# A change to a kernel

A Trainium2 kernel in Tile. Each change is traced through the code before it is run; then its result is given, and at the end why.

## The inputs

From the reference program:

~~~python
D_MODEL = 1024
BATCH = 1
SEQ = 2048
DEPTH = 1
N_MIXERS = 2
EPS = 1e-6
GLA_HEADS = 4
GLA_DK = D_MODEL // 2 // GLA_HEADS
GLA_DV = D_MODEL // GLA_HEADS
GLA_GATE_RANK = 16
GLA_GATE_TAU = 16.0
GLA_CHUNK = 64
GLA_IN = 2 * GLA_HEADS * GLA_DK + GLA_HEADS * GLA_DV + GLA_GATE_RANK + GLA_HEADS * GLA_DV
MLA_HEADS = 8
MLA_NOPE = 128
MLA_ROPE = 64
MLA_V = D_MODEL // MLA_HEADS
MLA_Q_LORA = D_MODEL // 4
MLA_KV_LORA = D_MODEL // 8
MLA_IN = MLA_Q_LORA + MLA_KV_LORA + MLA_ROPE
MLA_SCALE = (MLA_NOPE + MLA_ROPE) ** -0.5
ROPE_THETA = 10000.0
Q_BLOCK = 128
MOE_GROUPS = 8
MOE_PER_GROUP = 8
MOE_EXPERTS = MOE_GROUPS * MOE_PER_GROUP
MOE_TOPK = 2
MOE_FF = D_MODEL // 4
MOE_BLOCK = 128
kernel_name = 'hybrid_gla_mla_hier_moe'
_drawn_inputs = setup_inputs
def setup_inputs(seed: int = 0) -> dict:
    key = jax.random.key(seed)
    ks = jax.random.split(key, 24)
    f32 = jnp.float32
    n_gla = (DEPTH + N_MIXERS - 1) // N_MIXERS
    n_mla = DEPTH // N_MIXERS
    def nrm(k, shape, fan_in):
        return jax.random.normal(k, shape, f32) * (fan_in ** -0.5)
    def gain(k, shape):
        return 1.0 + 0.1 * jax.random.normal(k, shape, f32)
    x = jax.random.normal(ks[0], (BATCH, SEQ, D_MODEL), f32)
    offsets = jax.random.randint(ks[1], (BATCH, 1), 0, 4096, dtype=jnp.int32)
    positions = offsets + jnp.arange(SEQ, dtype=jnp.int32)[None, :]
    return {
        'x': x,
        'positions': positions,
        'attn_norm': gain(ks[2], (DEPTH, D_MODEL)),
        'ffn_norm': gain(ks[3], (DEPTH, D_MODEL)),
        'final_norm': gain(ks[4], (D_MODEL,)),
        'gla_w_in': nrm(ks[5], (n_gla, D_MODEL, GLA_IN), D_MODEL),
        'gla_w_gate': nrm(ks[6], (n_gla, GLA_GATE_RANK, GLA_HEADS * GLA_DK), GLA_GATE_RANK),
        'gla_b_gate': 0.1 * jax.random.normal(ks[7], (n_gla, GLA_HEADS * GLA_DK), f32),
        'gla_out_norm': gain(ks[8], (n_gla, GLA_DV)),
        'gla_w_o': nrm(ks[9], (n_gla, GLA_HEADS * GLA_DV, D_MODEL), GLA_HEADS * GLA_DV),
        'mla_w_in': nrm(ks[10], (n_mla, D_MODEL, MLA_IN), D_MODEL),
        'mla_q_norm': gain(ks[11], (n_mla, MLA_Q_LORA)),
        'mla_w_uq': nrm(ks[12], (n_mla, MLA_Q_LORA, MLA_HEADS, MLA_NOPE + MLA_ROPE), MLA_Q_LORA),
        'mla_kv_norm': gain(ks[13], (n_mla, MLA_KV_LORA)),
        'mla_w_uk': nrm(ks[14], (n_mla, MLA_KV_LORA, MLA_HEADS, MLA_NOPE), MLA_KV_LORA),
        'mla_w_uv': nrm(ks[15], (n_mla, MLA_KV_LORA, MLA_HEADS, MLA_V), MLA_KV_LORA),
        'mla_w_o': nrm(ks[16], (n_mla, MLA_HEADS * MLA_V, D_MODEL), MLA_HEADS * MLA_V),
        'moe_w_group': nrm(ks[17], (DEPTH, D_MODEL, MOE_GROUPS), D_MODEL),
        'moe_w_expert': nrm(ks[18], (DEPTH, D_MODEL, MOE_EXPERTS), D_MODEL),
        'moe_w1': nrm(ks[19], (DEPTH, MOE_EXPERTS, D_MODEL, MOE_FF), D_MODEL),
        'moe_w3': nrm(ks[20], (DEPTH, MOE_EXPERTS, D_MODEL, MOE_FF), D_MODEL),
        'moe_w2': nrm(ks[21], (DEPTH, MOE_EXPERTS, MOE_FF, D_MODEL), MOE_FF),
    }
def setup_inputs(seed=0):
    import zlib
    import numpy as np
    out = dict(_drawn_inputs(seed))
    spreads = {}
    factors = {}
    for name, (base, spread) in spreads.items():
        noise = np.random.default_rng([zlib.crc32(name.encode()), seed]).standard_normal(out[name].shape)
        drawn = base * np.exp(spread * noise) if base else spread * noise
        out[name] = __import__('jax').numpy.asarray(drawn.astype(out[name].dtype))
    for name, factor in factors.items():
        out[name] = (out[name] * factor).astype(out[name].dtype)
    return out
~~~

## The kernel

This version passes the check below. Parts that the changes do not touch are left out, as marked.

~~~python
# ... lines 1 to 3 stand in the diff
import concourse.tile as tile
from concourse import mybir
from concourse._compat import with_exitstack
from concourse.masks import make_identity
F32 = mybir.dt.float32
F32R = mybir.dt.float32r
BF16 = mybir.dt.bfloat16
I32 = mybir.dt.int32
U32 = mybir.dt.uint32
AF = mybir.ActivationFunctionType
OP = mybir.AluOpType
PSUM = bass.MemoryType.PSUM
DRAM = bass.MemoryType.DRAM
S = 2048
D = 1024
NT = S // 128
NK = D // 128
H = 4
DK = 128
DV = 256
RANK = 16
# ... lines 25 to 28 left out
BLK = 512
NB = S // BLK
E = 64
FF = 256
GR = 8
BIG = 1.0e30
NBIG = 31
SPARE = 6
CAP = 96
# ... lines 38 to 41 left out
def split(nc, hi, lo, src, scale=None):
    if scale is None:
        nc.scalar.activation(hi, src, AF.Copy)
        nc.vector.tensor_tensor(lo, src, hi.bitcast(F32), op=OP.subtract)
    else:
        nc.scalar.activation(hi, src, AF.Copy, scale=scale)
        nc.vector.scalar_tensor_tensor(lo, src, scale, hi.bitcast(F32), op0=OP.mult, op1=OP.subtract)
# ... lines 49 to 52 left out
def rsqrt_mean(nc, pool, ssq, n, width, tag):
    v = pool.tile([128, width], F32, name=tag + "v")
    nc.vector.tensor_scalar(v, ssq, 1.0 / n, EPS, op0=OP.mult, op1=OP.add)
    y = pool.tile([128, width], F32, name=tag + "y")
    nc.scalar.activation(y, v, AF.Ln)
    nc.scalar.activation(y, y, AF.Exp, scale=-0.5)
    t = pool.tile([128, width], F32, name=tag + "t")
    nc.vector.tensor_tensor(t, y, y, op=OP.mult)
    nc.vector.tensor_tensor(t, t, v, op=OP.mult)
    nc.vector.tensor_scalar(t, t, -0.5, 1.5, op0=OP.mult, op1=OP.add)
    nc.vector.tensor_tensor(y, y, t, op=OP.mult)
# ... lines 64 to 70 stand in the diff
        wk = ctx.enter_context(tc.tile_pool(name="g_wk", bufs=1, side="right", reuse_waits="tile"))
        vp = ctx.enter_context(tc.tile_pool(name="g_vp", bufs=5, side="right", reuse_waits="tile"))
        sm = ctx.enter_context(tc.tile_pool(name="g_sm", bufs=2, side="right", reuse_waits="tile"))
        ps = ctx.enter_context(tc.tile_pool(name="g_ps", bufs=1, space=PSUM, reuse_waits="tile"))
        ident = c["ident"]
        g_attn = one.tile([128, NK], F32, name="g_attn")
        nc.scalar.dma_start(g_attn, a["attn_norm"].rearrange("(k p) -> p k", p=128), allow_slow_non_contiguous=True)
        WQ, WV, HT = {}, {}, {}
        def raw_wqk(h, j):
            r = big_tile(big, F32)
            nc.sync.dma_start(r, a["w_qk"][h, :, j * D:(j + 1) * D])
            return r
        def raw_wvr(h, j):
            r = big_tile(big, F32)
            nc.sync.dma_start(r, a["w_vr"][h, :, j * D:(j + 1) * D])
            return r
        def split_w(raw, first, width, store, h):
            hi, lo = big_tile(big), big_tile(big)
            for i in range(D // width):
                sl = slice(i * width, (i + 1) * width)
                split(nc, hi[:, sl], lo[:, sl], raw[:, sl], g_attn[:, first + i:first + i + 1])
                store[h, first + i] = (hi[:, sl], lo[:, sl])
# ... lines 93 to 104 left out
        def load_x(h, b, j):
            hi, lo = big_tile(big), big_tile(big)
            nc.sync.dma_start(hi.bitcast(F32), s["hT"][b, j, 0])
            nc.sync.dma_start(lo.bitcast(F32), s["hT"][b, j, 1])
            HT[h, b, j] = (hi, lo)
        rx = {}
        for j in range(2):
# ... lines 112 to 114 left out
            split_w(rw, 4 * j, 256, WQ, 0)
            split_x(0, 2 * j, rx[2 * j])
            split_x(0, 2 * j + 1, rx[2 * j + 1])
        rv = [raw_wvr(0, j) for j in range(4)]
        onorm = one.tile([128, 2], F32, name="onorm")
        nc.gpsimd.dma_start(onorm, a["out_norm"].rearrange("(k p) -> p k", p=128), allow_slow_non_contiguous=True)
        wg = one.tile([128, H * DK], F32, name="wg")
        nc.gpsimd.memset(wg, 0.0)
        nc.gpsimd.dma_start(wg[0:RANK, :], a["w_gate"])
        nc.gpsimd.dma_start(wg[32:32 + RANK, :], a["w_gate"])
        nc.gpsimd.dma_start(wg[64:65, :], a["b_gate"])
        aT = one.tile([128, S], F32, name="aT")
        nc.gpsimd.memset(aT, 0.0)
        nc.gpsimd.memset(aT[64:65, :], 1.0)
        wa_raw = one.tile([128, NK, RANK], F32, name="wa_raw")
        nc.gpsimd.dma_start(wa_raw, a["w_a"].rearrange("(k p) r -> p k r", p=128))
        wa = one.tile([128, NK, 48], F32R, name="wa")
# ... lines 132 to 164 stand in the diff
            r = rsqrt_mean(nc, sm, ssq, D, 4, "xr")
            sl = slice(4 * b, 4 * b + 4)
            nc.vector.tensor_copy(rs[:, sl], r)
            nc.vector.tensor_tensor(rs2[:, sl], r, r, op=OP.mult)
            nc.vector.tensor_scalar(rsh[:, sl], r, 0.5, None, op0=OP.mult)
        def proj_a(b):
            bc = ps.tile([128, BLK], F32, name="misc", bufs=2)
            for t in range(4):
                dg = sm.tile([128, 128], F32, name="dg")
                nc.vector.tensor_scalar(dg, ident, rs[:, 4 * b + t:4 * b + t + 1], None, op0=OP.mult)
                nc.tensor.matmul(bc[:, t * 128:(t + 1) * 128], c["ones"], dg, start=True, stop=True)
            p = ps.tile([128, BLK], F32, name="misc", bufs=2)
            for k in range(NK):
                hi, lo = xk(0, b, k)
                nc.tensor.matmul(p[0:48, :], wa[:, k, :], hi, start=(k == 0), stop=False)
                nc.tensor.matmul(p[0:48, :], wa2[:, k, :], lo, start=False, stop=(k == NK - 1))
            bs = wk.tile([128, BLK], F32, name="gt_t")
            nc.scalar.activation(bs[0:48, :], bc[0:48, :], AF.Copy)
            nc.vector.tensor_tensor(aT[0:48, b * BLK:(b + 1) * BLK], p[0:48, :], bs[0:48, :], op=OP.mult)
        def xk(h, b, k):
            hi, lo = HT[h, b, k // 2]
            sl = slice(k % 2 * BLK, (k % 2 + 1) * BLK)
            return hi[:, sl], lo[:, sl]
        Q, K, V, GT, G = {}, {}, {}, {}, {}
        def proj_qk(n, which):
            h, b = divmod(n, NB)
            p = {w: ps.tile([128, BLK], F32, name="pq" if w == 0 else "pk") for w in which}
            for k in range(NK):
                for w in which:
                    o = slice(w * DK, (w + 1) * DK)
                    hi, lo = WQ[h, k]
                    mm3(nc, p[w], (hi[:, o], lo[:, o]), xk(h, b, k), k == 0, k == NK - 1)
            for w in which:
                (Q, K)[w][n] = p[w]
        PV = {}
        def proj_vr(n, t):
            proj_vr_mm(n, t)
            proj_vr_out(n, t)
        def proj_vr_mm(n, t):
            h, b = divmod(n, NB)
            p = ps.tile([128, 512], F32, name="pvr", bufs=2)
            sl = slice(t * 128, (t + 1) * 128)
# ... lines 207 to 210 left out
        def proj_vr_out(n, t):
            h, b = divmod(n, NB)
            p = PV[n, t]
            col = slice(4 * b + t, 4 * b + t + 1)
            v = vp.tile([128, 2, DV], F32R, name="v")
            split(nc, v[:, 0, :], v[:, 1, :], p[:, :DV], rs2[:, col])
            V[n, t] = v
            g = vp.tile([128, DV], F32, name="gt")
            nc.scalar.activation(g, p[:, DV:], AF.Tanh, scale=rsh[:, col])
            nc.vector.scalar_tensor_tensor(g, g, 1.0, p[:, DV:], op0=OP.add, op1=OP.mult)
            GT[n, t] = g
        NC = BLK // CH
        NP = BLK // 128
        def gates(n):
            h, b = divmod(n, NB)
            z = ps.tile([128, BLK], F32, name="misc", bufs=2)
            nc.tensor.matmul(z, wg[:, h * DK:(h + 1) * DK], aT[:, b * BLK:(b + 1) * BLK], start=True, stop=True)
            t = wk.tile([128, BLK], F32, name="gt_t")
            nc.scalar.preload_act_table_set(LN_EXP)
            nc.scalar.activation(t, z, AF.Abs)
            nc.scalar.activation(t, t, AF.Exp, scale=-1.0)
            nc.scalar.activation(t, t, AF.Ln, bias=1.0)
            nc.vector.scalar_tensor_tensor(t, z, 0.0, t, op0=OP.min, op1=OP.subtract)
            g = wk.tile([128, BLK], F32, name="gt_g")
            nc.vector.tensor_tensor_scan(g, reset, t, 0.0, OP.mult, OP.add)
            G[n] = (t, g)
        def decays(n):
# ... lines 238 to 240 left out
            qA = wk.tile([128, BLK], F32, name="qA")
# ... lines 242 to 256 left out
        def products(n):
# ... lines 258 to 275 left out
        KS, AT, ST, OG, SSQ = {}, {}, {}, {}, {}
        def chunk1(n, p):
            qA, kA, qX, kX, qI, dec2 = G[n]
            m = ps.tile([128, BLK], F32, name="misc", bufs=2)
            sl = slice(p * 128, (p + 1) * 128)
            nc.tensor.transpose(m[:, 128:256], kX[:, p, 0:2, :].rearrange("p c i -> p (c i)"), ident)
            nc.tensor.matmul(m[:, 0:128], kA[:, sl], qA[:, sl], start=True, stop=True)
            nc.tensor.matmul(m[0:CH, CH:128], kX[:, p, 2, :], qX[:, p, 2, :], start=True, stop=True)
            ks = sm.tile([128, 2, 128], F32R, name="ks")
            split(nc, ks[:, 0, :], ks[:, 1, :], m[:, 128:256])
            KS[n, p] = ks
            f = ATs[(n * 4 + p) % 2]
            nc.vector.copy_predicated(f, upto, m[:, 0:128])
            at = sm.tile([128, 2, 128], F32R, name="at")
            split(nc, at[:, 0, :], at[:, 1, :], f)
            AT[n, p] = at
        def chunk2(n, p):
# ... lines 293 to 295 left out
            at, ks, v = AT[n, p], KS[n, p], V[n, p]
# ... lines 297 to 317 left out
            nc.vector.tensor_tensor(og, po, GT[n, p], op=OP.mult)
            OG[n, p] = og
        def epi_a(n):
            b = n % NB
            sl = slice(4 * b, 4 * b + 4)
            w = sm.tile([128, 4], F32, name="orw")
            nc.vector.tensor_tensor(w, SSQ[n], rs2[:, sl], op=OP.mult)
            r = rsqrt_mean(nc, sm, w, DV, 4, "or")
            nc.vector.scalar_tensor_tensor(w, r, 0.5, rs2[:, sl], op0=OP.mult, op1=OP.mult)
            for p in range(4):
                nc.vector.tensor_scalar(OG[n, p], OG[n, p], w[:, p:p + 1], None, op0=OP.mult)
        def epi_b(n):
            h, b = divmod(n, NB)
            hi, lo = big_tile(big), big_tile(big)
            for half in range(2):
                m = ps.tile([128, BLK], F32, name="misc", bufs=2)
                for p in range(4):
                    nc.tensor.transpose(m[:, p * 128:(p + 1) * 128], OG[n, p][:, half * 128:(half + 1) * 128], ident)
                sl = slice(half * BLK, (half + 1) * BLK)
                split(nc, hi[:, sl], lo[:, sl], m, onorm[:, half:half + 1])
# ... lines 338 to 397 stand in the diff
                load_x(h1, b1, 0)
# ... lines 399 to 450 stand in the diff
        nc.gpsimd.iota(iota, pattern=[[1, E]], base=0, channel_multiplier=0, allow_small_or_imprecise_dtypes=True)
        diff = one.tile([128, 128], F32, name="rdiff")
        nc.gpsimd.iota(diff, pattern=[[1, 128]], base=0, channel_multiplier=-1, allow_small_or_imprecise_dtypes=True)
        before = one.tile([128, 128], BF16, name="before")
        nc.vector.tensor_scalar(before, diff, 0.0, None, op0=OP.is_gt)
        ones = one.tile([128, 128], BF16, name="onesb")
        nc.vector.memset(ones, 1.0)
        seen = one.tile([128, E], BF16, name="seen")
        nc.vector.memset(seen, 0.0)
        ent = one.tile([128, NT, 2, 2], I32, name="ent")
        nc.gpsimd.iota(ent[:, :, :, 0], pattern=[[256, NT], [1, 2]], base=0, channel_multiplier=2)
        spacer = one.tile([1, 1], F32, name="spacer")
# ... lines 463 to 498 stand in the diff
            pl = ps.tile([128, GR + E], F32, name="pl")
# ... lines 500 to 506 stand in the diff
            gi = sm.tile([128, 8], U32, name="gi")
            nc.vector.max(mx[:, 0, :], lg[:, 0:GR])
            nc.vector.max_index(gi, mx[:, 0, :], lg[:, 0:GR])
            gif = sm.tile([128, 1], F32, name="gif")
            nc.vector.tensor_copy(gif, gi[:, 0:1])
            pen = sm.tile([128, GR], F32, name="pen")
            nc.vector.tensor_scalar(pen, iota[:, :GR], gif, None, op0=OP.is_equal)
            nc.vector.tensor_scalar(pen, pen, 2 * BIG, -BIG, op0=OP.mult, op1=OP.add)
            le = sm.tile([128, E], F32, name="le")
            nc.vector.tensor_tensor(le.rearrange("p (g e) -> p g e", g=GR),
                                    lg[:, GR:].rearrange("p (g e) -> p g e", g=GR),
# ... lines 518 to 523 stand in the diff
            oh = sm.tile([128, 2, E], BF16, name="oh")
            for i in range(2):
# ... lines 526 to 540 stand in the diff
            pos = sm.tile([128, 2], F32, name="pos")
            pj = sm.tile([128, E], F32, name="pj")
            for i in range(2):
                nc.vector.scalar_tensor_tensor(pj, pr, 1.0, oh[:, i, :], op0=OP.mult, op1=OP.mult,
                                               accum_out=pos[:, i:i + 1])
# ... lines 546 to 558 stand in the diff
                    out=s["table"], out_offset=bass.IndirectOffsetOnAxis(ap=addr[:, i:i + 1], axis=0),
                    in_=ent[:, t, i, :], in_offset=None)
# ... lines 561 to 590 stand in the diff
class Experts:
    def __init__(self, tc, a, big):
        self.nc, self.a, self.big = tc.nc, a, big
        self.raw, self.w = {}, {}
        order = []
        for e in range(E + 1):
            order += [(e, 0), (e, 1), (e - 1, 4), (e - 1, 5), (e, 2), (e, 3)]
        self.order = [x for x in order if 0 <= x[0] < E]
        self.fetched = self.done = self.live = 0
    def tile(self, dtype=F32R):
        self.live += 1
        assert self.live <= NBIG
# ... lines 603 to 614 stand in the diff
            if self.done < len(self.order):
                x = self.order[self.done]
                self.done += 1
                hi, lo = self.tile(), self.tile()
                split(self.nc, hi, lo, self.raw.pop(x))
                self.free(1)
                self.w[x] = (hi, lo)
def phase_moe(tc, c, a, s, big, ex, plan):
    nc = tc.nc
    with ExitStack() as ctx:
        one = ctx.enter_context(tc.tile_pool(name="m_one", bufs=1, side="right", reuse_waits="tile"))
        wk = ctx.enter_context(tc.tile_pool(name="m_wk", bufs=2, side="right", reuse_waits="tile"))
        ps = ctx.enter_context(tc.tile_pool(name="m_ps", bufs=1, space=PSUM, reuse_waits="tile"))
        ident = c["ident"]
# ... lines 629 to 642 left out
        def xtrans(e):
            hi, lo = ex.tile(), ex.tile()
            for i in range(2):
# ... lines 646 to 649 left out
                sl = slice(i * 512, (i + 1) * 512)
# ... lines 651 to 654 left out
        def up(e, k0, k1):
# ... lines 656 to 658 left out
            for k in range(k0, k1):
                sl = slice(k * 128, k * 128 + CAP)
# ... lines 661 to 672 left out
        def htrans(e):
# ... lines 674 to 676 left out
            ht = wk.tile([128, 2, 2, 128], F32R, name="ht", bufs=1)
            split(nc, ht[:, 0, :, 0:CAP], ht[:, 1, :, 0:CAP], p[:, :, 0:CAP])
            HT[e] = ht
        def down_mm(e, k):
            if k == 0:
                PD[e] = [ps.tile([128, 512], F32, name="pd", bufs=2) for _ in range(2)]
            ht, w = HT[e], ex.w[e, 4 + k]
            for i in range(2):
                ws = slice(i * 512, (i + 1) * 512)
                mm3(nc, PD[e][i][0:CAP, :], (ht[:, 0, k, 0:CAP], ht[:, 1, k, 0:CAP]), (w[0][:, ws], w[1][:, ws]), k == 0, k == 1)
            ex.free(2)
        def down(e):
            y = ex.tile(F32)
            for i in range(2):
                nc.scalar.activation(y[0:CAP, i * 512:(i + 1) * 512], PD[e][i][0:CAP, :], AF.Copy,
                                     scale=tab[:, e, 1:2].bitcast(F32))
            nc.gpsimd.memset(spacer, 0.0)
            st = nc.gpsimd.indirect_dma_start(
                out=s["Y"], out_offset=bass.IndirectOffsetOnAxis(ap=aid[:, e:e + 1], axis=0),
                in_=y[0:CAP, :], in_offset=None, bounds_check=2 * S - 1, oob_is_err=False)
            for o in scat:
# ... lines 698 to 707 stand in the diff
            if live:
                up(e, 0, 2)
                ex.ahead()
            if e:
                htrans(e - 1)
            if live:
                up(e, 2, 4)
                ex.ahead()
            if e:
                down_mm(e - 1, 0)
                ex.ahead()
                down_mm(e - 1, 1)
                down(e - 1)
                ex.ahead()
# ... lines 722 to 725 left out
            ex.fetch(SPARE)
            if live:
# ... lines 728 to 736 left out
def plan_more(tc, s, one):
# ... lines 738 to 743 left out
    on = one.tile([128, E], F32, name="on")
# ... lines 745 to 753 left out
    nc.vector.scalar_tensor_tensor(junk, past, 1.0, on, op0=OP.mult, op1=OP.mult, accum_out=acc[:, 0:1])
    nc.vector.scalar_tensor_tensor(junk, past, 1.0, more, op0=OP.mult, op1=OP.mult, accum_out=acc[:, 1:2])
    todo = one.tile([128, 2], I32, name="todo")
# ... lines 757 to 764 left out
def phase_more(tc, c, a, s):
    nc = tc.nc
    with ExitStack() as ctx:
        one = ctx.enter_context(tc.tile_pool(name="o_one", bufs=1))
        ps = ctx.enter_context(tc.tile_pool(name="o_ps", bufs=1, space=PSUM))
        ident = c["ident"]
# ... lines 771 to 815 left out
def phase_tail(tc, c, a, s, x1s):
    nc = tc.nc
    GRP = 4
    with ExitStack() as ctx:
        one = ctx.enter_context(tc.tile_pool(name="t_one", bufs=1))
        wk = ctx.enter_context(tc.tile_pool(name="t_wk", bufs=14))
        sm = ctx.enter_context(tc.tile_pool(name="t_sm", bufs=2))
# ... lines 823 to 829 left out
        def add(t):
            y, x = YY[t], x1s[:, t, :]
            nc.vector.tensor_tensor(y[:, 0, :], y[:, 0, :], y[:, 1, :], op=OP.add)
            nc.vector.tensor_tensor(x, x, y[:, 0, :], op=OP.add)
            if t % GRP == 0:
                SS[t // GRP] = sm.tile([128, GRP], F32, name="ssq")
            nc.scalar.activation(y[:, 1, :], x, AF.Square, accum_out=SS[t // GRP][:, t % GRP:t % GRP + 1])
        def norm(g):
            r = rsqrt_mean(nc, sm, SS[g], D, GRP, "r")
            for i in range(GRP):
                t = g * GRP + i
                nc.vector.scalar_tensor_tensor(YY[t][:, 0, :], x1s[:, t, :], r[:, i:i + 1], gf, op0=OP.mult, op1=OP.mult)
                nc.sync.dma_start(a["out"][t * 128:(t + 1) * 128, :], YY[t][:, 0, :])
# ... lines 843 to 853 left out
        norm(NT // GRP - 1)
@with_exitstack
def trunk(ctx, tc, a):
    nc = tc.nc
    dram = ctx.enter_context(tc.tile_pool(name="dram", bufs=1, space=DRAM))
    s = {
        "hT": dram.tile([NB, NK // 2, 2, 128, D], F32, name="s_hT"),
        "oT": dram.tile([NB, H, 2, 128, D], F32, name="s_oT"),
        "h": dram.tile([S, D], F32, name="s_h"),
        "table": dram.tile([SLOTS * E, 2], I32, name="s_table"),
        "todo": dram.tile([128, 2], I32, name="s_todo"),
        "Y": dram.tile([2 * S, D], F32, name="s_Y"),
    }
    consts = ctx.enter_context(tc.tile_pool(name="consts", bufs=1))
    ctx.enter_context(tc.manual_schedule())
    c = {"ident": consts.tile([128, 128], F32, name="ident"), "ones": consts.tile([128, 128], F32, name="ones")}
    make_identity(nc, c["ident"])
# ... lines 871 to 899 stand in the diff
        with tc.tile_pool(name="init", bufs=1, side="right") as init:
            n = SLOTS * E // 128
            t = init.tile([128, n // 4, 2], I32, name="tinit")
            nc.gpsimd.memset(t[:, :, 0:1], NSENT)
# ... lines 904 to 910 stand in the diff
def layout(i):
    f = lambda n: np.asarray(i[n])
    x = f("x")[0]
    w = f("gla_w_in")[0]
    qk, vd = H * DK, H * DV
    q, k = w[:, :qk].reshape(D, H, DK), w[:, qk:2 * qk].reshape(D, H, DK)
    v, al = w[:, 2 * qk:2 * qk + vd].reshape(D, H, DV), w[:, 2 * qk + vd:2 * qk + vd + RANK]
    r = w[:, 2 * qk + vd + RANK:].reshape(D, H, DV)
    def heads(m):
        return m.reshape(NK, 128, H, -1).transpose(2, 1, 0, 3).reshape(H, 128, -1)
    w13 = np.concatenate([f("moe_w1")[0], f("moe_w3")[0]], axis=2)
    w13 = w13.reshape(E, NK, 128, 2 * FF).transpose(0, 2, 1, 3).reshape(E, 128, NK * 2 * FF)
    w2 = f("moe_w2")[0].reshape(E, 2, 128, D).transpose(0, 2, 1, 3).reshape(E, 128, 2 * D)
    arrays = {
        "x": x, "xT": x.reshape(NB, BLK, NK, 128).transpose(0, 3, 2, 1).reshape(NB, 128, NK * BLK),
        "attn_norm": f("attn_norm")[0], "ffn_norm": f("ffn_norm")[0], "final_norm": f("final_norm"),
        "w_qk": heads(np.concatenate([q, k], axis=2)), "w_vr": heads(np.concatenate([v, r], axis=2)),
        "w_a": al, "w_gate": f("gla_w_gate")[0], "b_gate": f("gla_b_gate"), "out_norm": f("gla_out_norm")[0],
        "w_o": f("gla_w_o")[0], "w_router": np.concatenate([f("moe_w_group")[0], f("moe_w_expert")[0]], axis=1),
        "w_moe": np.concatenate([w13, w2], axis=2),
# ... lines 931 to 943 left out
~~~

## The check

Each version is built for the chip and then run in the instruction-level simulator with its race detector on. The run must end, and the outputs must be finite and agree with the reference within bounds. A version can fail by a data race, a semaphore race, a deadlock, NaN or inf, wrong values, a read of memory that it has not written, or a refusal by the build. The simulator fills memory that was never written with NaN and refuses most reads of bytes that still belong to an earlier tile. Tile gives a tile its slot at its first write; tiles of one tag take their slots in the order in which the code first writes them, while other ready work may be reordered; a deadlock over slots is found when the kernel is built.

## Change 1, to the kernel above

~~~diff
--- before.py
+++ after.py
@@ -1,3 +1,4 @@
+from collections import deque
 from contextlib import ExitStack
 import numpy as np
 import concourse.bass as bass
@@ -64,7 +65,7 @@
     return y
 def big_tile(big, dtype=F32R):
     return big.tile([128, D], dtype, name="big")
-def phase_gla(tc, c, a, s, big, pre_out):
+def phase_gla(tc, c, a, s, big, ep):
     nc = tc.nc
     with ExitStack() as ctx:
         one = ctx.enter_context(tc.tile_pool(name="g_one", bufs=1, side="right", reuse_waits="tile"))
@@ -132,33 +133,34 @@
         wa2 = one.tile([128, NK, 48], F32R, name="wa2")
         nc.gpsimd.memset(wa.bitcast(F32), 0.0)
         nc.gpsimd.memset(wa2.bitcast(F32), 0.0)
-        nc.vector.tensor_tensor(wa_raw, wa_raw, g_attn[:, :, None].to_broadcast([128, NK, RANK]), op=OP.mult)
-        split(nc, wa[:, :, 0:RANK], wa[:, :, 32:32 + RANK], wa_raw)
-        nc.scalar.activation(wa2[:, :, 0:RANK], wa_raw, AF.Copy)
         reset = one.tile([128, BLK], F32, name="reset")
         nc.gpsimd.memset(reset, 1.0)
         nc.gpsimd.memset(reset.rearrange("p (c i) -> p c i", i=CH)[:, :, 0:1], 0.0)
         upto = one.tile([128, 128], I32, name="upto")
         diff = one.tile([128, 128], F32, name="diff")
         nc.gpsimd.iota(diff, pattern=[[1, 128]], base=0, channel_multiplier=-1, allow_small_or_imprecise_dtypes=True)
-        nc.vector.tensor_scalar(upto, diff, 0.0, None, op0=OP.is_ge)
         ATs = []
         for i in range(2):
             t = one.tile([128, 128], F32, name=f"AT{i}")
             nc.gpsimd.memset(t, 0.0)
             ATs.append(t)
+        def late_setup():
+            nc.vector.tensor_tensor(wa_raw, wa_raw, g_attn[:, :, None].to_broadcast([128, NK, RANK]), op=OP.mult)
+            split(nc, wa[:, :, 0:RANK], wa[:, :, 32:32 + RANK], wa_raw)
+            nc.scalar.activation(wa2[:, :, 0:RANK], wa_raw, AF.Copy)
+            nc.vector.tensor_scalar(upto, diff, 0.0, None, op0=OP.is_ge)
         rs = one.tile([128, NT], F32, name="rs")
         rs2 = one.tile([128, NT], F32, name="rs2")
         rsh = one.tile([128, NT], F32, name="rsh")
         BC = {}
         XS = {}
-        def load_stats(b):
-            for t in range(4):
-                XS[b, t] = sm.tile([128, D], F32, name="xs")
-                nc.sync.dma_start(XS[b, t], a["x"][b * BLK + t * 128:b * BLK + (t + 1) * 128, :])
-                if t == 0:
-                    XS[b] = sm.tile([128, 4], F32, name="xssq")
-                nc.scalar.activation(XS[b, t], XS[b, t], AF.Square, accum_out=XS[b][:, t:t + 1])
+        def load_stats(b, t):
+            XS[b, t] = sm.tile([128, D], F32, name="xs") if b else big_tile(big, F32)
+            nc.sync.dma_start(XS[b, t], a["x"][b * BLK + t * 128:b * BLK + (t + 1) * 128, :])
+        def square(b, t):
+            if t == 0:
+                XS[b] = sm.tile([128, 4], F32, name="xssq")
+            nc.scalar.activation(XS[b, t], XS[b, t], AF.Square, accum_out=XS[b][:, t:t + 1])
         def stats(b):
             ssq = XS[b]
             nc.scalar.preload_act_table_set(LN_EXP)
@@ -338,60 +340,83 @@
             nc.sync.dma_start(s["oT"][b, h, 0], hi.bitcast(F32))
             nc.sync.dma_start(s["oT"][b, h, 1], lo.bitcast(F32))
         N = H * NB
+        todo = deque()
+        def step():
+            if todo:
+                for f, *args in todo.popleft():
+                    f(*args)
+        def push(n):
+            todo.append([(chunk1, n, 0)])
+            for p in range(3):
+                todo.append([(chunk2, n, p), (chunk1, n, p + 1)])
+            todo.append([(chunk2, n, 3), (epi_a, n)])
+            todo.append([(epi_b, n)])
+        for t in range(4):
+            load_stats(0, t)
         proj_qk(0, (0, 1))
         for j in range(4):
             split_w(rv[j], 2 * j, 512, WV, 0)
-        load_stats(0)
+        for t in range(4):
+            square(0, t)
+        late_setup()
+        stats(0)
         proj_vr_mm(0, 0)
         proj_vr_mm(0, 1)
-        stats(0)
+        proj_vr_out(0, 0)
+        proj_vr_out(0, 1)
         for j in range(4):
             store_x(0, j)
-        proj_vr_out(0, 0)
-        proj_vr_out(0, 1)
-        proj_a(0)
-        gates(0)
-        decays(0)
-        products(0)
-        for n in range(N + 1):
+        for n in range(N):
             h, b = divmod(n, NB)
             h1, b1 = divmod(n + 1, NB)
-            live, prev, nxt = n < N, n - 1, n + 1 < N
+            nxt = n + 1 < N
             fresh = nxt and h1 == 0
             again = nxt and h1 > 0
             newh = nxt and h1 != h
             if fresh:
                 rx = {j: raw_x(b1, j) for j in (0, 1)}
-                load_stats(b1)
+                load_stats(b1, 0)
+                load_stats(b1, 1)
             if newh:
                 rq = [raw_wqk(h1, j) for j in range(2)]
-            if n:
-                if live:
-                    proj_qk(n, (0,))
-                chunk2(prev, 2)
-                chunk1(prev, 3)
-                if live and b == 0:
+            if n == 0:
+                proj_a(0)
+                gates(0)
+                decays(0)
+                products(0)
+                push(0)
+            else:
+                proj_qk(n, (0,))
+                step()
+                if b == 0:
                     split_w(rv[2], 4, 512, WV, h)
-                if live:
-                    proj_qk(n, (1,))
-                chunk2(prev, 3)
-                epi_a(prev)
-                if live:
-                    if b == 0:
-                        split_w(rv[3], 6, 512, WV, h)
-                    products(n)
+                proj_qk(n, (1,))
+                step()
+                if n == 1:
+                    step()
+                if b == 0:
+                    split_w(rv[3], 6, 512, WV, h)
             if fresh:
                 split_x(b1, 0, rx[0])
                 split_x(b1, 1, rx[1])
                 rx = {j: raw_x(b1, j) for j in (2, 3)}
                 store_x(b1, 0)
                 store_x(b1, 1)
+                square(b1, 0)
+                square(b1, 1)
+                load_stats(b1, 2)
+                load_stats(b1, 3)
+            if n > 1:
+                products(n)
+                push(n)
             if again and not newh:
                 load_x(h1, b1, 0)
-            if live and n:
+            if n:
                 proj_vr(n, 0)
-            if n:
-                epi_b(prev)
+                step()
+            if n == 1:
+                products(n)
+                push(n)
             if newh:
                 split_w(rq[0], 0, 256, WQ, h1)
                 split_w(rq[1], 4, 256, WQ, h1)
@@ -399,52 +424,99 @@
             if fresh:
                 split_x(b1, 2, rx[2])
                 split_x(b1, 3, rx[3])
+                square(b1, 2)
+                square(b1, 3)
                 stats(b1)
                 store_x(b1, 2)
                 store_x(b1, 3)
             if again:
                 load_x(h1, b1, 1)
                 load_x(h1, b1, 2)
-            if live:
-                if n:
-                    proj_vr(n, 1)
-                    chunk1(n, 0)
-                if again:
-                    load_x(h1, b1, 3)
-                if newh:
-                    rv = [raw_wvr(h1, j) for j in range(2)]
-                proj_vr(n, 2)
-                if n == N - 1:
-                    pre_out(0)
-                if not n:
-                    chunk1(n, 0)
-                if fresh:
-                    proj_a(b1)
-                chunk2(n, 0)
-                chunk1(n, 1)
-                proj_vr(n, 3)
-                if n == N - 1:
-                    pre_out(1)
-                chunk2(n, 1)
-                chunk1(n, 2)
-                if nxt:
-                    gates(n + 1)
-                    decays(n + 1)
-                if newh:
-                    rv += [raw_wvr(h1, j) for j in range(2, 4)]
-                    split_w(rv[0], 0, 512, WV, h1)
-                    split_w(rv[1], 2, 512, WV, h1)
-def phase_out(tc, c, a, s, big, wo, oT, load_o, x1s, pre_moe):
+            if n:
+                proj_vr(n, 1)
+                step()
+                if n == 1:
+                    step()
+            if again:
+                load_x(h1, b1, 3)
+            if newh:
+                rv = [raw_wvr(h1, j) for j in range(2)]
+            proj_vr(n, 2)
+            if not nxt:
+                ep.load_wo(range(0, 5))
+            if n:
+                step()
+            if fresh:
+                proj_a(b1)
+            proj_vr(n, 3)
+            step()
+            if nxt:
+                gates(n + 1)
+                decays(n + 1)
+            if newh:
+                rv += [raw_wvr(h1, j) for j in range(2, 4)]
+                split_w(rv[0], 0, 512, WV, h1)
+                split_w(rv[1], 2, 512, WV, h1)
+        ep.load_wo(range(5, NK))
+        ep.load_o(0, range(H))
+        pm = [ps.tile([128, 512], F32, name=t) for t in ("pq", "pk")]
+        ep.mm(pm, 0, 0, 4)
+        step()
+        ep.mm(pm, 0, 4, NK)
+        ep.add(pm, 0)
+        step()
+        pm = [ps.tile([128, 512], F32, name="pvr", bufs=2) for _ in range(2)]
+        ep.mm(pm, 1, 0, 4)
+        step()
+        ep.mm(pm, 1, 4, NK)
+        ep.add(pm, 1)
+class OutProj:
+    def __init__(self, tc, a, s, big):
+        self.nc, self.a, self.s, self.big = tc.nc, a, s, big
+        self.w, self.o, self.x1 = {}, {}, {}
+    def load_wo(self, ks):
+        for k in ks:
+            r = big_tile(self.big, F32)
+            self.nc.sync.dma_start(r, self.a["w_o"][k * 128:(k + 1) * 128, :])
+            hi, lo = big_tile(self.big), big_tile(self.big)
+            split(self.nc, hi, lo, r)
+            self.w[k] = (hi, lo)
+    def load_o(self, b, heads):
+        for h in heads:
+            hi, lo = big_tile(self.big), big_tile(self.big)
+            self.nc.sync.dma_start(hi.bitcast(F32), self.s["oT"][b, h, 0])
+            self.nc.sync.dma_start(lo.bitcast(F32), self.s["oT"][b, h, 1])
+            self.o[b, h] = (hi, lo)
+    def mm(self, pm, t, k0, k1):
+        b, j = divmod(t, 4)
+        for k in range(k0, k1):
+            hi, lo = self.o[b, k // 2]
+            sl = slice(k % 2 * BLK + j * 128, k % 2 * BLK + (j + 1) * 128)
+            whi, wlo = self.w[k]
+            for xo, w in ((hi, whi), (hi, wlo), (lo, whi)):
+                for i in range(2):
+                    self.nc.tensor.matmul(pm[i], xo[:, sl], w[:, i * 512:(i + 1) * 512],
+                                          start=(k == 0 and w is whi and xo is hi), stop=(k == NK - 1 and xo is lo))
+    def add(self, pm, t):
+        x = big_tile(self.big, F32)
+        self.nc.sync.dma_start(x, self.a["x"][t * 128:(t + 1) * 128, :])
+        for i in range(2):
+            sl = slice(i * 512, (i + 1) * 512)
+            self.nc.vector.tensor_tensor(x[:, sl], pm[i], x[:, sl], op=OP.add)
+        self.x1[t] = x
+def phase_out(tc, c, a, s, big, ep, x1s, ex):
     nc = tc.nc
     with ExitStack() as ctx:
         one = ctx.enter_context(tc.tile_pool(name="r_one", bufs=1, side="right", reuse_waits="tile"))
         sm = ctx.enter_context(tc.tile_pool(name="r_sm", bufs=2, side="right", reuse_waits="tile"))
         ps = ctx.enter_context(tc.tile_pool(name="r_ps", bufs=1, space=PSUM, reuse_waits="tile"))
         ident = c["ident"]
-        for t in range(NT):
+        for t in range(2, NT):
             nc.gpsimd.dma_start(x1s[:, t, :], a["x"][t * 128:(t + 1) * 128, :])
         wr = one.tile([128, NK, GR + E], F32, name="wr")
         nc.scalar.dma_start(wr, a["w_router"].rearrange("(k p) r -> p k r", p=128))
+        gcol = one.tile([128, NK], F32, name="gcol")
+        nc.scalar.dma_start(gcol, a["ffn_norm"].rearrange("(k p) -> p k", p=128), allow_slow_non_contiguous=True)
         gff = one.tile([128, D], F32, name="gff")
         nc.scalar.dma_start(gff, bass.AP(tensor=a["ffn_norm"].tensor, offset=a["ffn_norm"].offset, ap=[[0, 128], [1, D]]))
         iota = one.tile([128, E], F32, name="iota")
@@ -463,36 +535,35 @@
         scat = []
         nc.scalar.preload_act_table_set(LN_EXP)
         PM, X, LG, HT, R = {}, {}, {}, {}, {}
+        nc.vector.tensor_tensor(wr, wr, gcol[:, :, None].to_broadcast([128, NK, GR + E]), op=OP.mult)
         def out_proj(t, k0, k1):
-            b, j = divmod(t, 4)
             if k0 == 0:
                 PM[t] = [ps.tile([128, 512], F32, name=f"pm{i}", bufs=2) for i in range(2)]
-            for k in range(k0, k1):
-                hi, lo = oT[b, k // 2]
-                sl = slice(k % 2 * BLK + j * 128, k % 2 * BLK + (j + 1) * 128)
-                whi, wlo = wo[k]
-                for xo, w in ((hi, whi), (hi, wlo), (lo, whi)):
-                    for i in range(2):
-                        nc.tensor.matmul(PM[t][i], xo[:, sl], w[:, i * 512:(i + 1) * 512],
-                                         start=(k == 0 and w is whi and xo is hi), stop=(k == NK - 1 and xo is lo))
+            ep.mm(PM[t], t, k0, k1)
         def finish(t):
             x1 = x1s[:, t, :]
-            for i in range(2):
-                sl = slice(i * 512, (i + 1) * 512)
-                nc.vector.tensor_tensor(x1[:, sl], PM[t][i], x1[:, sl], op=OP.add)
+            if t in ep.x1:
+                nc.scalar.activation(x1, ep.x1[t], AF.Copy)
+            else:
+                for i in range(2):
+                    sl = slice(i * 512, (i + 1) * 512)
+                    nc.vector.tensor_tensor(x1[:, sl], PM[t][i], x1[:, sl], op=OP.add)
             h = big_tile(big, F32)
             ssq = sm.tile([128, 1], F32, name="ssq")
             nc.scalar.activation(h, x1, AF.Square, accum_out=ssq)
             r = rsqrt_mean(nc, sm, ssq, D, 1, "r")
-            nc.vector.scalar_tensor_tensor(h, x1, r, gff, op0=OP.mult, op1=OP.mult)
+            X[t] = (h, r)
+        def norm(t):
+            h, r = X[t]
+            nc.vector.scalar_tensor_tensor(h, x1s[:, t, :], r, gff, op0=OP.mult, op1=OP.mult)
             nc.sync.dma_start(s["h"][t * 128:(t + 1) * 128, :], h)
-            X[t] = h
         def transpose(t):
             hT = big_tile(big, F32)
             for i in range(2):
                 p = ps.tile([128, 512], F32, name="ptr", bufs=2)
                 for k in range(4):
-                    nc.tensor.transpose(p[:, k * 128:(k + 1) * 128], X[t][:, (4 * i + k) * 128:(4 * i + k + 1) * 128], ident)
+                    kk = 4 * i + k
+                    nc.tensor.transpose(p[:, k * 128:(k + 1) * 128], x1s[:, t, kk * 128:(kk + 1) * 128], ident)
                 nc.scalar.activation(hT[:, i * 512:(i + 1) * 512], p, AF.Copy)
             HT[t] = hT
         def logits(t):
@@ -500,7 +571,7 @@
             for k in range(NK):
                 nc.tensor.matmul(pl, HT[t][:, k * 128:(k + 1) * 128], wr[:, k, :], start=(k == 0), stop=(k == NK - 1))
             LG[t] = sm.tile([128, GR + E], F32, name="lg")
-            nc.vector.tensor_copy(LG[t], pl)
+            nc.vector.tensor_scalar(LG[t], pl, X[t][1], None, op0=OP.mult)
         def choose(t):
             lg = LG[t]
             mx = sm.tile([128, 2, 8], F32, name="mx")
@@ -518,6 +589,12 @@
                                     pen[:, :, None].to_broadcast([128, GR, E // GR]), op=OP.min)
             ei = sm.tile([128, 8], U32, name="ei")
             nc.vector.max(mx[:, 1, :], le)
+            neg = sm.tile([128, 2], F32, name="neg")
+            nc.vector.tensor_scalar(neg, mx[:, :, 0], -1.0, None, op0=OP.mult)
+            ex = sm.tile([128, 2, 8], F32, name="ex")
+            sums = sm.tile([128, 2], F32, name="sums")
+            nc.scalar.activation(ex[:, 0, :], lg[:, 0:GR], AF.Exp, bias=neg[:, 0:1], accum_out=sums[:, 0:1])
+            nc.scalar.activation(ex[:, 1, :], mx[:, 1, :], AF.Exp, bias=neg[:, 1:2], accum_out=sums[:, 1:2])
             nc.vector.max_index(ei, mx[:, 1, :], le)
             ef = sm.tile([128, 2], F32, name="ef")
             nc.vector.tensor_copy(ef, ei[:, 0:2])
@@ -526,15 +603,16 @@
                 nc.vector.tensor_scalar(oh[:, i, :], iota, ef[:, i:i + 1], None, op0=OP.is_equal)
             m = sm.tile([128, E], BF16, name="m")
             nc.vector.tensor_tensor(m, oh[:, 0, :], oh[:, 1, :], op=OP.add)
-            neg = sm.tile([128, 2], F32, name="neg")
-            nc.vector.tensor_scalar(neg, mx[:, :, 0], -1.0, None, op0=OP.mult)
-            ex = sm.tile([128, 2, 8], F32, name="ex")
-            sums = sm.tile([128, 2], F32, name="sums")
-            nc.scalar.activation(ex[:, 0, :], lg[:, 0:GR], AF.Exp, bias=neg[:, 0:1], accum_out=sums[:, 0:1])
-            nc.scalar.activation(ex[:, 1, :], mx[:, 1, :], AF.Exp, bias=neg[:, 1:2], accum_out=sums[:, 1:2])
-            R[t] = (m, oh, ef, ex, sums)
+            rc = sm.tile([128, 3], F32, name="rc")
+            nc.vector.reciprocal(rc[:, 0:2], sums)
+            p = sm.tile([128, 3], F32, name="p")
+            nc.vector.tensor_scalar(p[:, 0:2], ex[:, 1, 0:2], rc[:, 1:2], None, op0=OP.mult)
+            nc.vector.tensor_tensor(p[:, 2:3], p[:, 0:1], p[:, 1:2], op=OP.add)
+            nc.vector.reciprocal(rc[:, 2:3], p[:, 2:3])
+            nc.vector.tensor_scalar(ent[:, t, :, 1].bitcast(F32), p[:, 0:2], rc[:, 2:3], rc[:, 0:1], op0=OP.mult, op1=OP.mult)
+            R[t] = (m, oh, ef)
         def place(t):
-            m, oh, ef, ex, sums = R[t]
+            m, oh, ef = R[t]
             pr = ps.tile([128, E], F32, name="prk")
             nc.tensor.matmul(pr, before, m, start=True, stop=False)
             nc.tensor.matmul(pr, ones, seen, start=False, stop=True)
@@ -546,13 +624,6 @@
             addr = sm.tile([128, 2], I32, name="addr", bufs=4)
             nc.vector.scalar_tensor_tensor(addr, pos, float(E), ef, op0=OP.mult, op1=OP.add)
             nc.vector.tensor_tensor(seen, seen, m, op=OP.add)
-            rc = sm.tile([128, 3], F32, name="rc")
-            nc.vector.reciprocal(rc[:, 0:2], sums)
-            p = sm.tile([128, 3], F32, name="p")
-            nc.vector.tensor_scalar(p[:, 0:2], ex[:, 1, 0:2], rc[:, 1:2], None, op0=OP.mult)
-            nc.vector.tensor_tensor(p[:, 2:3], p[:, 0:1], p[:, 1:2], op=OP.add)
-            nc.vector.reciprocal(rc[:, 2:3], p[:, 2:3])
-            nc.vector.tensor_scalar(ent[:, t, :, 1].bitcast(F32), p[:, 0:2], rc[:, 2:3], rc[:, 0:1], op0=OP.mult, op1=OP.mult)
             for i in range(2):
                 nc.gpsimd.memset(spacer, 0.0)
                 st = nc.gpsimd.indirect_dma_start(
@@ -561,30 +632,42 @@
                 for o in scat:
                     tc.declare_no_dep(st.ins, o.ins, reason="every slot is written once")
                 scat.append(st)
-        for t in range(NT + 2):
+        ex.live = 5
+        for t in range(2):
+            finish(t)
+            norm(t)
+        transpose(0)
+        logits(0)
+        for t in range(2, NT + 2):
+            last = t == NT - 1
             if t < NT:
-                ahead = t // 4 + 1 if t // 4 + 1 < NB else None
-                if ahead and t % 4 == 3:
-                    load_o(ahead, (0,))
+                ahead = t // 4 + 1 if t % 4 == 3 and t // 4 + 1 < NB else None
+                if ahead:
+                    ep.load_o(ahead, (0,))
                 out_proj(t, 0, 4)
-                if ahead and t % 4 == 3:
-                    load_o(ahead, (1, 2))
-            if 1 <= t <= NT:
+                if ahead:
+                    ep.load_o(ahead, (1, 2))
+            if t <= NT:
                 transpose(t - 1)
             if t < NT:
                 out_proj(t, 4, NK)
-                if ahead and t % 4 == 3:
-                    load_o(ahead, (3,))
-            if t >= 2:
-                place(t - 2)
-            if 1 <= t <= NT:
+                if ahead:
+                    ep.load_o(ahead, (3,))
+                finish(t)
+                if last:
+                    ex.fetch(9, 4, nc.scalar)
+            if t <= NT:
+                if t == NT:
+                    ex.fetch(9, 2, nc.scalar)
                 logits(t - 1)
+            choose_now = [t - 2] if t < NT else [t - 2] if t == NT else [NT - 1]
+            for u in choose_now:
+                choose(u)
+                if t >= NT:
+                    ex.fetch(9, 4, nc.scalar)
+                place(u)
             if t < NT:
-                finish(t)
-            if 1 <= t <= NT:
-                choose(t - 1)
-            if t == NT - 1:
-                pre_moe()
+                norm(t)
         pc = ps.tile([128, E], F32, name="pl")
         nc.tensor.matmul(pc, ones, seen, start=True, stop=True)
         nc.vector.tensor_copy(s["counts"], pc)
@@ -603,12 +686,13 @@
         return big_tile(self.big, dtype)
     def free(self, n):
         self.live -= n
-    def fetch(self, spare):
-        while self.fetched < len(self.order) and self.live + spare < NBIG:
+    def fetch(self, spare, limit=None, queue=None):
+        while self.fetched < len(self.order) and self.live + spare < NBIG and limit != 0:
+            limit = limit - 1 if limit else limit
             e, j = self.order[self.fetched]
             self.fetched += 1
             r = self.tile(F32)
-            self.nc.sync.dma_start(r, self.a["w_moe"][e, :, j * D:(j + 1) * D])
+            (queue or self.nc.sync).dma_start(r, self.a["w_moe"][e, :, j * D:(j + 1) * D])
             self.raw[e, j] = r
     def ahead(self, n=1):
         for _ in range(n):
@@ -698,10 +782,12 @@
                 tc.declare_no_dep(st.ins, o.ins, reason="every row is written once")
             scat.append(st)
             ex.free(1)
+        ex.live -= 5
         gather(0)
         gather(1)
         ex.ahead(3)
         xtrans(0)
+        ex.fetch(SPARE, None, nc.scalar)
         ex.ahead(1)
         for e in range(E + 1):
             live = e < E
@@ -871,29 +957,11 @@
     nc.gpsimd.memset(c["ones"], 1.0)
     s["counts"] = consts.tile([128, E], F32, name="counts")
     nc.scalar.preload_act_table_set(LN_EXP)
-    wo, oT = {}, {}
     with ExitStack() as main:
         big = main.enter_context(tc.tile_pool(name="bigs", bufs=NBIG, side="left"))
         ex = Experts(tc, a, big)
-        def load_o(b, heads):
-            for h in heads:
-                hi, lo = big_tile(big), big_tile(big)
-                nc.sync.dma_start(hi.bitcast(F32), s["oT"][b, h, 0])
-                nc.sync.dma_start(lo.bitcast(F32), s["oT"][b, h, 1])
-                oT[b, h] = (hi, lo)
-        def load_wo(k):
-            r = big_tile(big, F32)
-            nc.sync.dma_start(r, a["w_o"][k * 128:(k + 1) * 128, :])
-            hi, lo = big_tile(big), big_tile(big)
-            split(nc, hi, lo, r)
-            wo[k] = (hi, lo)
-        def pre_out(i):
-            for k in (range(0, 5) if i == 0 else range(5, NK)):
-                load_wo(k)
-        def pre_moe():
-            ex.fetch(9)
-        phase_gla(tc, c, a, s, big, pre_out)
-        load_o(0, range(H))
+        ep = OutProj(tc, a, s, big)
+        phase_gla(tc, c, a, s, big, ep)
         xp = ctx.enter_context(tc.tile_pool(name="x1", bufs=1, side="right", reuse_waits="tile"))
         x1s = xp.tile([128, NT, D], F32, name="x1s")
         plan = ctx.enter_context(tc.tile_pool(name="plan", bufs=1, side="right", reuse_waits="tile"))
@@ -904,7 +972,7 @@
             nc.gpsimd.memset(t[:, :, 1:2], 0)
             for i in range(4):
                 nc.gpsimd.dma_start(s["table"].rearrange("(i p n) w -> i p n w", i=4, p=128)[i], t)
-        phase_out(tc, c, a, s, big, wo, oT, load_o, x1s, pre_moe)
+        phase_out(tc, c, a, s, big, ep, x1s, ex)
         phase_moe(tc, c, a, s, big, ex, plan)
     phase_more(tc, c, a, s)
     phase_tail(tc, c, a, s, x1s)
~~~

### Trace

1. The diff, in order:
   - `deque` is imported. `phase_gla` takes `ep`.
   - The DVE/ACT part of the `wa`, `wa2` and `upto` setup moves into `late_setup`.
   - `load_stats` splits into a load and `square`. For b = 0 it uses tag `big` in place of `xs`.
   - The chunk pipeline becomes a queue, `todo`/`step`/`push`. `products(n)` and `epi_b` move.
   - Output tiles 0 and 1 are projected at the end of `phase_gla`, in banks `pq`, `pk` and `pvr`, into `ep.x1`.
   - `OutProj` replaces `wo`, `oT`, `load_o` and `load_wo`.
   - `phase_out` gets `gcol` and a scaled `wr`. It transposes raw `x1s` and multiplies the logits by `r`. `norm` is separate, and `choose`/`place` are staggered.
   - The gate probabilities move into `choose`.
   - `Experts.fetch` gains `limit` and `queue`. `ex.live = 5` is undone in `phase_moe`.

2. Late setup. Are `wa`, `wa2` and `upto` written before use? The gpsimd memsets stay before it, and `late_setup()` is issued before `stats(0)`. The first reader of `wa` is `proj_a(0)` in iteration 0. The first reader of `upto` is `chunk1(0, 0)`, later still. `rs`, `rs2` and `rsh` are written by `stats(0)`, before `proj_vr_out(0, 0)` reads `rs2` and `rsh`.

3. `big` slots in the prologue. After the x splits, WQ holds 4 and HT 8. `rv` holds 4 and the b = 0 stats tiles 4, which makes 20. The first WV pair gives 22. Each further j adds two and lets one raw go, so the peak is under 31. The four stats tiles end at `square(0, t)`. In iteration 0, WQ 4, HT 8 and WV 8 make 20. The next block adds 8, giving 28, plus short-lived raws consumed by their splits.

4. The step queue by hand. One push is A0 = c1(0), A1 = c2(0),c1(1), A2 = c2(1),c1(2), A3 = c2(2),c1(3), A4 = c2(3),epi_a, A5 = epi_b.
   - n = 0: `push(0)`, one step, A0. Five are left.
   - n = 1: A1, A2, A3 run, then `proj_vr(1, 0)`, A4, `products(1)`, `push(1)`, `proj_vr(1, 1)`, A5(0), A0(1), `proj_vr(1, 2)`, A1(1), `proj_vr(1, 3)`, A2(1).
   - n = 2: A3(1), A4(1), `products(2)`, `push(2)`, `proj_vr(2, 0)`, A5(1), `proj_vr(2, 1)`, A0(2), then A1(2), A2(2).
   - n = 15 ends with A3, A4 and A5 left. The tail holds exactly three `step()` calls.

5. Does `products(n)` overwrite wk tiles (bufs=1) still needed by block n-1? At n = 1 it follows A4(0), and at n = 2 it follows A4(1), so all of c1 and c2 have been issued. `decays(1)` now precedes c1(0,1) to c1(0,3). The old code already issued `decays(n+1)` before `chunk1(n, 3)`, `chunk2(n, 2)` and `chunk2(n, 3)`, which read all members of `G[n]`. The decay body is left out, and the printed lines show no new kind of overlap.

6. `v` and `gt`, bufs=5. At `proj_vr(1, 0)`, V[0,0..3] plus the new one make 5, and V[0,0..2] are already consumed. `proj_vr(1, 1)` comes after c2(0,3). Does `chunk2(n, t)` find V written? c2(1,0) follows `proj_vr(1, 2)` and c2(0,3) follows `proj_vr(0, 3)`. `ks` and `at` with 2 buffers see at most two live, since c1(p+1) follows c2(p). Epi_b(0) precedes c2(1,0), so the OG tiles alternate as before.

7. Epi_b at n = 1 now comes after the x splits: 28 live plus its pair is 30, within 31. For n > 1 it comes before them.

8. `xs`, 2 buffers: loads 0 and 1, squares 0 and 1, loads 2 and 3, squares 2 and 3, `stats`. Each reuse follows its reader. `proj_a(b1)` follows `stats(b1)`, and `gt_t` is taken by `bs` and then by `gates`, in the old order.

9. The tail of `phase_gla`. `load_wo(range(0, 5))` gives 10 tiles beside HT 8 and WV 8: 26 plus a raw. After `proj_vr(15, 3)` those 16 are free. wo 16 plus `load_o(0)` 8 make 24, an x tile 25, the epi_b pair 27, the second x 28. `s["oT"][0, h]` was written by epi_b of n = 0, 4, 8, 12, all issued. `pq` and `pk` were last read by `products(15)`, `pvr` by `proj_vr_out`. In each bank one accumulation group starts at k = 0 with hi·whi and stops at k = 7 with lo. By the Trainium skill's PSUM page `first_mm` clears bits only in its own bank, so interleaved chunk matmuls in other banks leave the partial sums alone.

10. `x1s[:, 0:2]` is no longer loaded by DMA. `finish(0)` and `finish(1)` write it whole from `ep.x1`, before `norm` and `transpose` read. Tiles 2 to 15 are loaded and then added to PM.

11. Algebra: the logits are r · Σ x1·(g·w), equal to the old (x1·r·g)·w up to rounding. `r` is [128,1] fp32, a legal scalar operand, and `pl` is the only PSUM tensor input. `gcol` uses the same layout (k p → p k) as `wr`.

12. `r` (2 buffers): iteration t issues `finish(t)` before `logits(t-1)`, so r(t) and r(t-1) are live. r(t-2) was last read in iteration t-1. In the prologue, r(0) is read by `logits(0)` before `finish(2)`. `lg`: `logits(t-1)` reuses the slot of t-3, chosen in iteration t-1. t = 16 chooses 14, t = 17 chooses 15, so every tile is placed once, in order. `ent[:, t, :, 1]` is written in `choose`, before the scatter. The name `ex` inside `choose` is local, so the outer `ex.fetch` still finds Experts.

13. `big` in `phase_out`, t = 3: 24, plus head 0 gives 26. After k 0..3 the old heads 0 and 1 are dead, so adding heads 1 and 2 gives 26 again, plus an h and an hT. That fits.

14. PSUM in `phase_out`: pm0 and pm1 with 2 each, `ptr` 2, `pl` 1, `prk` 1: eight banks, unchanged.

15. Fetch counts: `limit` 4, 2, 4, 4 give 14 raws and live 19, under 22. At t = 15 the fetch follows the last `out_proj`, so wo and oT are dead. `None != 0` leaves the loop unlimited. In `phase_moe` live is 14, `ahead(3)` finds raws, and `fetch(SPARE, None, nc.scalar)` stops at 25. The next `ahead(1)` gives 26, below the assert of 31. A DMA issued on ACT waits only for slots whose last readers come earlier in the code, so no cycle forms.

16. Weighing: no fault follows from the printed lines. The riskiest new access is r(t-1) read in `logits(t-1)` after `finish(t)` has taken the other of two slots, and the loop order closes it. The left-out `decays` and `products` bodies remain, since three `misc` tiles now pass between them at n = 1 where one did. The forecast is a pass.

Verdict before the run: it passes the check (chance of passing: 80 in 100).

### Result

The version deadlocked.

~~~text
DeadlockException: Deadlock detected!
Tile qA_603 (needed by I-612, InstActivation from kernel.py::252) is waiting for a slot of tag 'qA' (without tag= or offset=, a tile's tag is its name) of pool 'g_wk' (bufs=1); all of that tag's slots are held by qA_409.
If the tiles on a line above must be live at the same time, raise bufs= for their tag or give some of them another tag.
  line 1008, in kernel: with tile.TileContext(nc) as tc:
~~~

## Trying a fix

The activation I-612 needs qA_603 for its write, while qA_409 holds the only `qA` slot of `g_wk`. The numbers fit `decays(1)` and block 0. Iteration 0 runs one `step()`, so `decays(1)` follows only `chunk1(0, 0)`. The ScalarE queue then waits for the matmul of `chunk1(0, 3)`, but the `at` and `ks` splits that chunks 1 and 2 need stand behind that wait: a cycle. Step 5 of the trace saw the new order and passed it. Of the readers of `qA`, the old loop left only `chunk1(n, 3)` behind `decays(n + 1)`, with its operands ready for the tensor queue. The repair must run A0, A1 and A2 before `decays(1)`. Block 1 then starts with A3 to A5 queued like every later block, so its extra steps and late `products` go. Another buffer would spend space on a startup imbalance.

~~~diff
--- before.py
+++ after.py
@@ -393,6 +393,4 @@
                 proj_qk(n, (1,))
                 step()
-                if n == 1:
-                    step()
                 if b == 0:
                     split_w(rv[3], 6, 512, WV, h)
@@ -407,5 +405,5 @@
                 load_stats(b1, 2)
                 load_stats(b1, 3)
-            if n > 1:
+            if n:
                 products(n)
                 push(n)
@@ -415,7 +413,4 @@
                 proj_vr(n, 0)
                 step()
-            if n == 1:
-                products(n)
-                push(n)
             if newh:
                 split_w(rq[0], 0, 256, WQ, h1)
@@ -435,7 +430,5 @@
             if n:
                 proj_vr(n, 1)
-                step()
-                if n == 1:
-                    step()
+            step()
             if again:
                 load_x(h1, b1, 3)
@@ -445,6 +438,5 @@
             if not nxt:
                 ep.load_wo(range(0, 5))
-            if n:
-                step()
+            step()
             if fresh:
                 proj_a(b1)
~~~

Iteration 0 now runs A0, A1 and A2, so only `chunk1(0, 3)` still reads the old `qA` after `decays(1)`, as in the old loop. Every later iteration takes six steps and leaves three, which the tail consumes. At n = 1 `epi_b(0)` moves between the x splits: about 28 `big` tiles there and 30 at the later splits, within 31. A second fault in the tail or in `phase_out` may have been hidden, but a pass is likelier. Chance of passing: 77 in 100.

The patched version passed the check.

The run confirms that the slot cycle at `decays(1)` is gone and that the tail and `phase_out` pass the check; the patched version was not run on a chip. The patch cures the fault. It gives up the deferral of A1 and A2 of block 0 into iteration 1, with the extra steps and late `products(1)`; A3 to A5 are still left for iteration 1. Calling `decays` later, after the step that holds `chunk1(n, 3)`, is another place to mend. The line of `decays` that writes `qA` is left out; that it runs on ScalarE comes from the message. No hunk was tested alone.

## Why change 1 failed

The rule, from the check's account of slots and the queue order of the engines: a slot frees only after its tile's last use, so where `manual_schedule` keeps each engine's instructions in the written order, as here, that use must not need work queued behind the writer that waits for the slot.

Before the change, the ScalarE `split` activations of `chunk1(n, 2)` were queued ahead of `decays(n + 1)`. They freed the `misc` slot that `chunk1(n, 3)` took next, so its matmul could still run.

On a chip. The build stops while the instructions are being ordered, so no program exists and nothing reaches a chip.

The trace in hindsight. Step 5 went wrong. It saw that `decays(1)` precedes three chunks of block 0, then closed with "no new kind of overlap" because the old code issued `decays(n+1)` before `chunk1(n, 3)`. The number of chunks left was treated as harmless.

The two `misc` slots show why the number matters. After the `z` of `gates(1)`, the `m` of `chunk1(0, 3)` needs the slot of the `m` of `chunk1(0, 1)`, and `split(nc, ks[:, 0, :], ks[:, 1, :], m[:, 128:256])` reads that one on ACT, behind the wait.

Step 16 even counted "three `misc` tiles" where one had passed, but did not follow them against the two slots. It named the `r` slots in `phase_out` as the riskiest access instead. That was wrong: the printed lines give the one `qA` slot, its three remaining readers and the two `misc` slots, which is enough to doubt the order, although the engine that writes the new `qA` is known only from the message. Step 7 is false in a point that did not decide the result: at n = 2 `epi_b(1)` comes after the first two x splits and before the last two, not before all of them. The queue counts in step 4 hold, including one step in iteration 0. The patched version raises that count to three and passes.

To carry over. When a software pipeline is restaged so that a slot is claimed again, in code order, before more of the old tile's readers, follow each remaining reader through the slots and engine queues it needs. Check that none waits on work queued behind the blocked writer, above all in the first trip, where the pipeline fills differently.
